# A change to a kernel

A Trainium2 kernel in raw Bass. Each change is traced through the code before it is run; then its result is given, and at the end why.

## The inputs

From the reference program:

~~~python
D_MODEL = 1024
BATCH = 1
SEQ = 256
DEPTH = 1
CHUNK = 64
EPS = 1e-6
D_CONV = D_MODEL
CONV_K = 31
SSM_EXPAND = 2
D_INNER = SSM_EXPAND * D_MODEL
SSM_HEADDIM = 64
SSM_HEADS = D_INNER // SSM_HEADDIM
SSM_GROUPS = 4
SSM_HPG = SSM_HEADS // SSM_GROUPS
SSM_STATE = 128
SSM_CONV_K = 4
N_BRANCHES = 2
IN_GLU = 2 * D_CONV
IN_Z = D_INNER
IN_XBC = D_INNER + 2 * SSM_GROUPS * SSM_STATE
IN_DT = SSM_HEADS
IN_GATE = N_BRANCHES * D_MODEL
D_IN_PROJ = IN_GLU + IN_Z + IN_XBC + IN_DT + IN_GATE
MOE_GROUPS = 8
MOE_EXPERTS_PER_GROUP = 8
N_EXPERTS = MOE_GROUPS * MOE_EXPERTS_PER_GROUP
MOE_TOP_K = 2
D_FF_EXPERT = D_MODEL // 2
MOE_BLOCK = 128
DEPTH_2 = 2
MLA_HEADS = 8
MLA_NOPE = 64
MLA_ROPE = 32
MLA_QK = MLA_NOPE + MLA_ROPE
MLA_V = 64
MLA_Q_RANK = 384
MLA_KV_RANK = 256
ROPE_BASE = 10000.0
Q_BLOCK = 128
GLA_HEADS = 4
GLA_DK = 64
GLA_DV = 128
GLA_GATE_RANK = 16
GLA_TAU = 16.0
GLA_CHUNK = 64
S5_CH = 512
S5_GROUP = 16
S5_GROUPS = S5_CH // S5_GROUP
S5_STATE = 64
def setup_inputs(seed=0):
    out = dict(first_inputs(seed))
    for name, value in second_inputs(seed + 1).items():
        if name != "x":
            out[name + "_2"] = value
    return out
def setup_inputs(seed=0):
    import zlib
    import numpy as np
    out = dict(_drawn_inputs(seed))
    spreads = {}
    factors = {'norm1_g': 7.474,
     'cv_dw_b': 8.0,
     'cv_ln_g': 8.0,
     'cv_ln_b': 8.0,
     'ssm_conv_b': 8.0,
     'd_skip': 99.575,
     'ssm_norm_g': 8.0,
     'b_grp': 8.0,
     'b_er': 7.026,
     'norm1_g_2': 2.864,
     'mla_q_norm_g_2': 8.0,
     'mla_kv_norm_g_2': 8.0,
     'mla_q_head_g_2': 8.0,
     'mla_k_head_g_2': 8.0,
     'gla_b_gate_2': 2.951,
     'gla_out_g_2': 5.898,
     's5_lam_re_2': 64.0,
     's5_lam_im_2': 16.573,
     's5_b_re_2': 31.744,
     's5_b_im_2': 31.768,
     's5_c_re_2': 32.36,
     's5_c_im_2': 32.544,
     's5_log_dt_2': 21.202,
     's5_b_glu_2': 58.622,
     'gate_b_2': 8.0,
     'norm2_g_2': 4.143}
    for name, (base, spread) in spreads.items():
        noise = np.random.default_rng([zlib.crc32(name.encode()), seed]).standard_normal(out[name].shape)
        drawn = base * np.exp(spread * noise) if base else spread * noise
        out[name] = jnp.asarray(drawn.astype(out[name].dtype))
    for name, factor in factors.items():
        out[name] = (out[name] * factor).astype(out[name].dtype)
    return out
~~~

## The kernel

This version passes the check below. Parts that the changes do not touch are left out, as marked.

~~~python
from contextlib import ExitStack
import numpy as np
import concourse.bass as bass
from concourse import mybir
F32 = mybir.dt.float32
I32 = mybir.dt.int32
U32 = mybir.dt.uint32
F32R = mybir.dt.float32r
ALU = mybir.AluOpType
ACT = mybir.ActivationFunctionType
AX = mybir.AxisListType
D = 1024
T = 256
NK = D // 128
NSLOT = 6
NBLK = 80
NEAR = 8
NMORE = NBLK - NEAR
BLKROWS = 32
TAPS = 5
NEXP = 64
EPS = 1e-6
ROUND = 12582912.0
TWO_PI = 6.283185307179586
C1 = 6.28125
C2 = 1.93500518798828125e-3
C3 = 3.0199159819e-7
PAR = [("c", 8), ("bada", 48), ("n1g", 8), ("cw", 248), ("cb", 8), ("lng", 8), ("lnb", 8), ("sw", 96), ("sb", 24),
       ("dtb", 1), ("alog", 1), ("dsk", 16), ("sng", 16), ("n2g", 8), ("fg", 8)]
for _l in range(2):
    PAR += [(f"{_n}{_l}", _w) for _n, _w in (
        ("n1g", 8), ("qng", 3), ("kvg", 2), ("glab", 2), ("gog", 1), ("lre", 16), ("lim", 16), ("ldt", 16),
        ("s5d", 4), ("s5bg", 4), ("gateb", 24), ("n2g", 8))]
CONST = [("ident", 128), ("ones", 128), ("amask", 128), ("lmask", 128), ("before", 128), ("iota", 256), ("upto", 64),
         ("kthr", 8), ("shift", 1), ("m64", 64), ("first", 2), ("id32", 32), ("cos", 32), ("sin", 32), ("index", 1)]
ROWS = [("brt", 72), ("qhg0", 96), ("khg0", 96), ("qhg1", 96), ("khg1", 96)]
def offsets(table):
    at, out = 0, {}
    for name, width in table:
        out[name] = (at, width)
        at += width
    return out, at
# ... lines 43 to 48 stand in the diff
    "mm_pt": ("mm_x", 24), "mm_spread": ("mm_rt", 2), "ginv": ("tail", 24), "mm_q": ("x_turned", 8),
    "cut_high": ("fallen", 32), "cut_low": ("pos", 2), "gate_high": ("nt", 4), "gate_low": ("table", 2), "oc_high": ("logits", 1), "oc_low": ("dst", 2),
    "mid_mean": ("neg", 2), "mid_inverse": ("dv", 2), "out_half": ("group_sum", 2), "demodulated": ("asg", 2), "ff_high": ("high", 16), "ff_low": ("low", 16), "mm_ff": ("mm_tail", 24),
    "angle": ("ada_row", 12), "eb": ("exp", 32), "exped": ("ln1p", 1), "gate_ln": ("n1", 8), "nh": ("silu_c", 1), "w_high": ("silu_c", 9), "gelu": ("silu_c", 23), "glu": ("sg", 8),
    "groot": ("uc_high", 8), "gsq": ("xa", 24), "head_root": ("xt", 24), "mg_high": ("yc_high", 8), "n_high": ("z_high", 8), "hid_high": ("zg", 32),
    "at": ("centred", 8), "bc": ("col", 1), "branch": ("conv", 24), "fraction": ("dt", 1), "gate_in": ("gt", 4),
    "gqk": ("mod", 12), "h_mid": ("mu", 1), "h_out": ("n1_scaled", 8), "uc_sum": ("pads", 2), "head_sum": ("pads", 3), "expert_end0": ("par", 16), "expert_end1": ("x", 16), "expert_end2": ("const", 16), "hid_low": ("rest", 1), "hid_sq": ("taps", 8), "hid_sum": ("cs_parts", 1),
    "inner": ("ut", 8), "ket": ("uc_low", 8), "latent": ("uc_unit", 8), "mg": ("weighed", 32), "mg_low": ("xdt", 8), "n_low": ("y", 16),
    "n_mid": ("yc", 8), "neg_max": ("yc_low", 8), "oa": ("yz", 16), "ob": ("z_low", 8), "oc": ("zn", 16), "nl": ("eps", 2), "w_low": ("eps", 10), "outer": ("eps", 24),
}
class Line:
    def __init__(self, e, sem):
        self.e, self.sem, self.count, self.last = e, sem, {}, None
    def after(self, *results):
        for r in results:
            self.e.wait_ge(*r)
        if not results and self.last is not None:
            self.e.wait_ge(*self.last)
            self.last = None
        return self.e
    def done(self, ins, sem=None):
        sem = self.sem if sem is None else sem
        n = self.count[sem.name] = self.count.get(sem.name, 0) + 1
        ins.then_inc(sem, 1)
        self.last = (sem, n)
        return self.last
class Ring:
    def __init__(self, e, banks, named, emptied):
        self.e, self.banks, self.open, self.named, self.emptied = e, list(banks), set(), named, emptied
    def take(self, name):
        b = next(b for b in self.banks if b not in self.open)
        self.banks.remove(b)
        self.banks.append(b)
        self.open.add(b)
        self.named[name] = b
        if b in self.emptied:
            self.e.wait_ge(*self.emptied.pop(b))
        return b
    def until(self, b, sem, n):
        self.open.discard(b)
        self.emptied[b] = (sem, n)
class Kernel:
    def __init__(self, nc, ctx, a, out):
        self.nc, self.ctx, self.a, self.out = nc, ctx, a, out
        self.sems = {}
        single = [ctx.enter_context(nc.psum_tensor(f"pb{i}", [128, 512], F32)) for i in range(2)]
        self.pair = ctx.enter_context(nc.psum_tensor("pb2", [128, 2, 512], F32))
        self.pb = single + [self.pair[:, i, :] for i in range(2)] + [ctx.enter_context(nc.psum_tensor(f"pb{i}", [128, 512], F32)) for i in range(4, 8)]
        self.h = self.sb("h", [128, NK, T])
        po, pn = offsets(PAR)
        co, cn = offsets(CONST)
        ro, rn = offsets(ROWS)
        self.par_t, self.const_t, self.rows_t = self.sb("par", [128, pn]), self.sb("const", [128, cn]), self.sb("rows", [128, rn])
        self.par = lambda name: self.par_t[:, po[name][0]:po[name][0] + po[name][1]]
        self.con = lambda name: self.const_t[:, co[name][0]:co[name][0] + co[name][1]]
        self.row = lambda name: self.rows_t[:, ro[name][0]:ro[name][0] + ro[name][1]]
        self.mod = self.sb("mod", [128, 48])
        self.gain = self.sb("gain", [128, 16])
        self.misc = self.sb("misc", [128, 256])
        self.tab = self.sb("tab", [128, NMORE + 4], I32)
        with ExitStack() as first:
            self.ring = first.enter_context(nc.sbuf_tensor("ring", [128, NSLOT, 4096], F32))
            self.ar = first.enter_context(nc.sbuf_tensor("ar", [128, 93, 256], F32))
        self.raw = self.sb("raw", [128, 2, 4096], F32R)
        self.parts = self.sb("parts", [128, 4, 4096], F32R)
        self.act = self.sb("act", [128, 80, 256], F32R)
        self.eps = self.misc[:, 0:1]
        self.quarter = self.misc[:, 2:3]
        self.sc = self.misc[:, 8:16]
        self.shift = nc.dram_tensor("shift", (D,), F32, kind="Internal").ap()
        self.held, self.bank = {}, {}
    def sb(self, name, shape, dt=F32):
        return self.ctx.enter_context(self.nc.sbuf_tensor(name, shape, dt))
    def s(self, name):
        name = AFTER[name][0] if name in AFTER else name
        if name not in self.sems:
            self.sems[name] = self.ctx.enter_context(self.nc.semaphore(f"s_{name}"))
        return self.sems[name]
    def at(self, name, n):
        return self.s(name), AFTER[name][1] + n if name in AFTER else n
# ... lines 129 to 170 left out
    at = ADDED[name]
# ... lines 172 to 177 left out
    at, sums = ADDED[name], k.tiles(89, 1)[:, 0, :]
# ... lines 179 to 191 left out
        before = m - 2 if (m - 2) % 4 else m - 3
# ... lines 193 to 204 left out
def root(k, o, r, end, width):
# ... lines 206 to 209 left out
    o.done(o.after().activation(k.tiles(87, 1)[:, 0, :], k.pb[SUMS][:, 0:T], ACT.Sqrt, scale=1.0 / width, bias=k.eps), k.s("root"))
# ... lines 211 to 258 left out
def mixer_sp(k, e):
    a, w_in = k.a, k.a["w_in"]
    e.dma_start(k.par_t[:, :], a["par"]).then_inc(k.s("par"), 16)
# ... lines 262 to 534 left out
def mixer_ac(k, e, o):
    m_ = Mix(k)
    n1, uc, xa, z, g = m_.n1, m_.uc, m_.xa, m_.z, m_.g
    e.wait_ge(*k.at("par", 16))
    e.wait_ge(*k.at("eps", 2))
    o.done(o.after().activation(k.sc, k.par("c"), ACT.Silu), k.s("silu_c"))
# ... lines 541 to 551 left out
    for i in range(8):
        e.wait_ge(*k.at("n1_scaled", i + 1))
        o.done(e.activation(n1[:, i, :], n1[:, i, :], ACT.Identity, bias=k.mod[:, i:i + 1]), k.s("n1"))
# ... lines 555 to 560 left out
    for blk in range(2):
# ... lines 562 to 564 left out
        for i in range(4):
# ... lines 566 to 568 left out
            o.done(e.activation(m_.sg[:, i, :], k.pb[k.bank["b", 4 * blk + i]][:, 0:T], ACT.Sigmoid), k.s("sg"))
    for half in range(2):
        split_high(k, o, 3, half)
    sw = k.par("sw").rearrange("p (m j) -> p m j", j=4)
    for m in range(24):
# ... lines 574 to 580 left out
        acc = k.pb[k.bank["x", m]][:, 0:T]
        o.done(e.activation(m_.xt[:, m % 3, 3:259], acc, ACT.Copy))
        o.done(e.activation(xa[:, m, :], acc, ACT.Identity, scale=sw[:, m, 3:4], bias=k.par("sb")[:, m:m + 1]), k.s("xt"))
# ... lines 584 to 588 left out
    o.done(o.after().activation(m_.ex, m_.ex, ACT.Exp, scale=-1.0))
    o.done(o.after().activation(m_.ea, k.par("alog"), ACT.Exp))
    o.done(o.after().activation(m_.ex, m_.ex, ACT.Ln, bias=1.0), k.s("ln1p"))
    fills = [0]
    def filler():
# ... lines 594 to 598 left out
        acc = k.pb[k.bank["f", n]][:, 0:T]
        if n < 16:
            o.done(e.activation(z[:, n, :], acc, ACT.Silu), k.s("zg"))
        else:
            o.done(e.activation(g[:, n - 16, :], acc, ACT.Sigmoid), k.s("zg"))
# ... lines 604 to 606 left out
    def decay(h):
# ... lines 608 to 612 left out
        o.done(e.activation(lbuf[:, 0:128], bc[:, 0:128], ACT.Relu, scale=-1.0, bias=c0))
        o.done(e.activation(lbuf[:, 128:256], bc[:, 128:256], ACT.Relu, scale=-1.0, bias=cr))
        o.done(e.activation(lbuf[:, 256:384], bc[:, 128:256], ACT.Relu, scale=-1.0, bias=c1), k.s("fallen"))
# ... lines 616 to 657 left out
    for m in range(8):
        e.wait_ge(*k.at("uc_unit", m + 1))
        o.done(e.activation(uc[:, m, :], uc[:, m, :], ACT.Silu, scale=k.par("lng")[:, m:m + 1], bias=k.par("lnb")[:, m:m + 1]))
# ... lines 661 to 700 left out
def mixer_ve(k, e, o):
# ... lines 702 to 709 left out
    def ada_add(blk):
        e.wait_ge(*k.at("ada_columns", blk + 1))
        c0 = 4 * blk
        o.done(o.after().tensor_tensor(k.mod[:, c0:c0 + 4], k.pb[k.bank["mod", blk]][:, 0:4], k.par("bada")[:, c0:c0 + 4], ALU.add), k.s("mod"))
    e.wait_ge(*k.at("par", 16))
    for blk in range(4):
        ada_add(blk)
    o.done(o.after().scalar_tensor_tensor(m_.g1, k.mod[:, 8:16], 1.0, k.par("n1g"), ALU.add, ALU.mult))
# ... lines 718 to 727 left out
    cw = k.par("cw").rearrange("p (m j) -> p m j", j=31)
    taps, ready, made = [0], [0], {}
    def run_taps(n):
        for _ in range(min(n, ready[0] - taps[0])):
# ... lines 732 to 735 left out
            if j == 0:
                made[m] = o.done(e.tensor_scalar(uc[:, m, :], ut[:, m, 0:T], cw[:, m, 0:1], k.par("cb")[:, m:m + 1], ALU.mult, ALU.add))
# ... lines 738 to 755 left out
    sw = k.par("sw").rearrange("p (m j) -> p m j", j=4)
# ... lines 757 to 774 left out
    o.done(o.after().tensor_scalar(dt, k.pb[k.bank["dt", 0]][:, 0:T], k.par("dtb"), None, ALU.add), k.s("dt"))
# ... lines 776 to 806 left out
    def gather(m):
        e.wait_ge(*k.at("mixed", 2 * m + 2))
        t = o.done(e.scalar_tensor_tensor(xa[:, m, :], xa[:, m, :], k.par("dsk")[:, m:m + 1], k.pb[k.bank["y", m]][:, 0:T], ALU.mult, ALU.add), k.s("y"))
# ... lines 810 to 812 left out
    def norm(grp):
# ... lines 814 to 817 left out
        for i in range(4):
            m = 4 * grp + i
            o.done(e.scalar_tensor_tensor(z[:, m, :], z[:, m, :], k.par("sng")[:, m:m + 1], inv, ALU.mult, ALU.mult), k.s("zn"))
# ... lines 821 to 875 left out
    for j in range(8):
        if j == 6:
            yc_low(7)
            o.done(e.scalar_tensor_tensor(g2, k.mod[:, 32:40], 1.0, k.par("n2g"), ALU.add, ALU.mult))
# ... lines 880 to 887 left out
        for n in range(TAIL_GROUPS[j - 1] if j else 0, TAIL_GROUPS[j]):
            acc = k.pb[k.bank["tail", n]][:, 0:T]
            e.wait_ge(*k.at("mm_tail", n + 1))
            m = n % 8
            if n < 8:
                o.done(e.tensor_tensor(m_.yc[:, m, :], acc, g[:, 8 + m, :], ALU.mult), k.s("tail"))
            elif n < 16:
                t = o.done(e.tensor_tensor(m_.tmp[:, m % 2, :], acc, g[:, m, :], ALU.mult), k.s("tail"))
# ... lines 896 to 898 left out
            else:
                t = o.done(e.scalar_tensor_tensor(k.h[:, m, :], acc, k.mod[:, 16 + m:17 + m], k.h[:, m, :], ALU.mult, ALU.add), k.s("tail"))
# ... lines 901 to 913 left out
        self.at, self.f = 0, k.flat(8, 1280)
# ... lines 915 to 950 left out
    where, at = HOMES[n % MATRICES]
# ... lines 952 to 1025 left out
def moe_pe(k, e, emptied):
# ... lines 1027 to 1053 left out
    def count_more(step):
        p = k.pb[more]
        e.wait_ge(*k.at("blocks", step))
        if step == 1:
            e.matmul(p[0:64, 2:5], k.con("upto")[0:64, :], v.nb, start=True, stop=True)
            e.matmul(p[0:64, 5:8], ones[0:64, 0:64], v.nb, start=True, stop=True).then_inc(k.s("counted"), 1)
        elif step == 2:
            e.matmul(p[0:64, 8:9], k.con("upto")[0:64, :], v.pick[:, 0:1], start=True, stop=True)
# ... lines 1062 to 1083 left out
    def quad(q):
# ... lines 1085 to 1100 left out
        for r in range(2):
# ... lines 1102 to 1115 left out
            ring.until(b, *k.at("gated" if r else "silu_h", q + 1))
# ... lines 1117 to 1124 left out
        e.wait_ge(*k.at("gated", q + 1))
# ... lines 1126 to 1149 left out
    for m in range(8):
        emptied[3 + m // 2] = k.at("h_moe", m + 1)
# ... lines 1152 to 1159 left out
def moe_ac(k, e, o):
# ... lines 1161 to 1163 left out
    o.done(o.after().activation(v.root, k.pb[SUMS][:, 0:2], ACT.Sqrt, scale=1.0 / D, bias=k.eps), k.s("root"))
# ... lines 1165 to 1167 left out
    for n in range(4):
        e.wait_ge(*k.at("n2_turned", n + 1))
        o.done(e.activation(v.nt[:, n // 2, 512 * (n % 2):512 * (n % 2) + 512], k.pb[k.bank["nt", n]][:, :], ACT.Identity, scale=v.inv[:, n // 2:n // 2 + 1]), k.s("nt"))
    for tt in range(2):
        e.wait_ge(*k.at("neg", tt + 1))
        o.done(o.after().activation(v.junk[:, tt, :], v.lg[:, tt, 0:8], ACT.Exp, bias=v.neg[:, tt:tt + 1], accum_out=v.ssum[:, tt:tt + 1]), k.s("group_sum"))
# ... lines 1174 to 1191 left out
    for m in range(8):
        e.wait_ge(*k.at("h_moe", m + 1))
# ... lines 1194 to 1196 left out
    o.done(o.after().activation(k.tiles(87, 1)[:, 0, :], k.tiles(89, 1)[:, 0, :], ACT.Sqrt, scale=1.0 / D, bias=k.eps), k.s("root"))
def moe_sum(k, m):
    return k.pb[3 + m // 2][:, 256 * (m % 2):256 * (m % 2) + 256]
def moe_ve(k, e, o):
# ... lines 1201 to 1205 left out
    o.done(e.tensor_tensor(k.misc[:, 20:28], k.par("fg"), k.par("n1g0"), ALU.mult))
    o.done(e.tensor_tensor(squared_gain(k), k.par("fg"), k.par("fg"), ALU.mult))
# ... lines 1208 to 1300 left out
    def quad(q):
# ... lines 1302 to 1335 left out
        o.done(o.after().tensor_tensor(v.hs, v.hs, k.pb[k.bank["h", 2 * q + 1]][:, :], ALU.mult), k.s("gated"))
# ... lines 1337 to 1352 left out
    for m in range(8):
        if m == 4:
            e.wait_ge(*k.at("combined", QUADS))
        t.append(o.done(e.scalar_tensor_tensor(k.h[:, m, :], moe_sum(k, m), k.mod[:, 40 + m:41 + m], k.h[:, m, :], ALU.mult, ALU.add), k.s("h_moe")))
# ... lines 1357 to 1386 left out
UNITS += [(f"gate{m}", (2736 + 128 * m, 3248 + 128 * m) if m % 4 == 0 else None, 128 * (m % 4), 128, "ac") for m in range(24)]
# ... lines 1388 to 1394 left out
    on = UNITS[i][4]
    n = sum(u[4] == on for u in UNITS)
    return f"unit_{on}", l * n + sum(u[4] == on for u in UNITS[:i + 1])
def after_unit(k, e, l, name):
    sem, n = emptied(name, l)
    e.wait_ge(*k.at(sem, n))
class Units:
# ... lines 1402 to 1410 left out
    def upto(self, name):
        self.asked = max(self.asked, AT[name] + 1)
        while self.n <= AT[name]:
            self.n += next(self.parts)
# ... lines 1415 to 1419 left out
PHASES += [(_p, 0) for _p in ("intra", "inside", "ket", "state", "st", "inner", "inner_kept", "outer", "outer_kept", "gsq", "gss", "groot", "ginv", "ob")]
# ... lines 1421 to 1424 left out
def weave(units, main, space, first_branch, settled=False, leading=False):
    units.upto("kpe1")
    for step, tiles in enumerate(TILES):
        if leading:
            units.more(tiles)
        if settled and PHASES[2 * step] == ("head_roots", 1):
            units.more(1)
            units.settle()
# ... lines 1433 to 1436 left out
        if not leading:
            units.more(tiles)
        main(*PHASES[2 * step + 1])
        if settled:
            units.settle()
    units.upto("gate15")
def first_branch_of(step):
    at = sum(FIRST_BRANCH[:step])
    return range(at, at + FIRST_BRANCH[step]) if step >= 0 else range(0)
class Layer:
    def __init__(self, k, l):
# ... lines 1448 to 1452 left out
        self.gate = k.tiles(41, 24)
# ... lines 1454 to 1469 left out
        self.at = k.scratch(17, 512).rearrange("p (b n) -> p b n", b=2)
# ... lines 1471 to 1522 left out
    at, (slot, count) = UNITS[i][2], k.held[l, name]
# ... lines 1524 to 1531 left out
    before = [FRONT[t] for t in range(s) if FRONT_HOME[t] == FRONT_HOME[s]]
# ... lines 1533 to 1561 left out
def layer_sp(k, e, l, slots):
# ... lines 1563 to 1567 left out
        at = AT[name]
# ... lines 1569 to 1571 left out
    def branch(br, i):
        name = BRANCHES[br][0]
        slots.load(e, name, i, [128, 4, 1024], w_tile(a[name][l], 0, 4, 0, 1024), ("mm_branch", 24 * l + 8 * br + 8))
# ... lines 1575 to 1601 left out
def layer_pe(k, e, l, emptied_by):
# ... lines 1603 to 1610 left out
        for i, (name, cols, at, wide, on) in enumerate(UNITS):
# ... lines 1612 to 1659 left out
    units = Units(unit_parts())
    def project(tt, hb, what):
        ts, at = slice(128 * tt, 128 * tt + 128), 4 * l + 2 * tt + hb
# ... lines 1663 to 1710 left out
    def main(phase, i):
# ... lines 1712 to 1733 left out
        elif phase == "exp" and i == 0:
            w = landed("lr_gate", [16, 256])
            after_unit(k, e, l, "lr")
# ... lines 1737 to 1755 left out
        elif phase == "inside":
# ... lines 1757 to 1763 left out
        elif phase == "state":
            db = [mla_ring.take(("d", 2 * l + n)) for n in range(2)]
            e.wait_ge(*k.at("ket", l + 1))
            after_unit(k, e, l, "gv1")
# ... lines 1768 to 1816 left out
    def inputs(u):
        c = u // 2
        after_unit(k, e, l, f"su{c}")
# ... lines 1820 to 1852 left out
    def branch(br, m, ring):
        name, x = BRANCHES[br][0], (v.oa, v.ob, v.oc)[br]
        w, at = None if br == 2 else landed(name, [128, 4, 1024]), 24 * l + 8 * br + m
        e.wait_ge(*k.at(("oa", "ob", "oc")[br], (4 * l + 4, 2 * l + 2, l + 1)[br]))
        b = ring.take(("branch", at))
        if br == 2:
# ... lines 1859 to 1874 left out
    weave(units, main, space, first_branch, leading=True)
# ... lines 1876 to 1878 left out
    for br in (1, 2):
        for m in range(8):
            branch(br, m, wide)
        if br == 1:
            units.upto("gate23")
# ... lines 1884 to 1952 left out
    else:
        o.e.wait_ge(*k.at("mm_unit", NUNIT * (l + 1)))
    for i in range(2):
        o.done(o.e.activation(high[:, 4 * i:4 * i + 4, :], raw[:, 4 * i:4 * i + 4, :], ACT.Copy), k.s("ff_high"))
def ff_low(k, o, l, j):
    raw, (low, high) = ff_raw(k, o.e, l, j), halves(k, j, [8, 512])
    for i in range(2):
        o.e.wait_ge(*k.at("ff_high", 2 * (NSPLIT * l + j) + i + 1))
        o.done(o.e.tensor_tensor(low[:, 4 * i:4 * i + 4, :], raw[:, 4 * i:4 * i + 4, :], high[:, 4 * i:4 * i + 4, :].bitcast(F32), ALU.subtract), k.s("ff_low"))
def space_steps_ac(k, e, o, l, part):
    p = Layer(k, l).p
    if part == 0:
        o.done(o.after().activation(p["st"], k.par(f"ldt{l}"), ACT.Exp), k.s("s5_step"))
    else:
        e.wait_ge(*k.at("s5_r", l + 1))
        o.done(e.activation(p["th"], p["a"], ACT.Tanh, scale=0.5))
        o.done(e.activation(p["s1"], p["r"], ACT.Sin))
        o.done(e.activation(p["sh"], p["r"], ACT.Sin, scale=0.5), k.s("s5_sin"))
def space_steps_ve(k, e, o, l, part):
    p, li = Layer(k, l).p, k.par(f"lim{l}")
    def tt_(to, x, y, op, sem=None):
        o.done(o.after().tensor_tensor(to, x, y, op), sem)
    def ts_(to, x, s1, s2, op0, op1, sem=None):
        o.done(o.after().tensor_scalar(to, x, s1, s2, op0, op1), sem)
    def stt_(to, x, s1, y, op0, op1, sem=None):
        o.done(o.after().scalar_tensor_tensor(to, x, s1, y, op0, op1), sem)
    if part == 0:
        ts_(p["lr"], k.par(f"lre{l}"), -1e-4, None, ALU.min, ALU.bypass)
        e.wait_ge(*k.at("s5_step", l + 1))
        tt_(p["a"], p["lr"], p["st"], ALU.mult)
        tt_(p["b"], li, p["st"], ALU.mult)
        ts_(p["kr"], p["b"], 1.0 / TWO_PI, ROUND, ALU.mult, ALU.add)
        ts_(p["kr"], p["kr"], ROUND, None, ALU.subtract, ALU.bypass)
    elif part == 1:
        stt_(p["r"], p["kr"], -C1, p["b"], ALU.mult, ALU.add)
        stt_(p["r"], p["kr"], -C2, p["r"], ALU.mult, ALU.add)
        stt_(p["r"], p["kr"], -C3, p["r"], ALU.mult, ALU.add)
        ts_(p["r"], p["r"], 3.14159250, -3.14159250, ALU.min, ALU.max, k.s("s5_r"))
    elif part == 2:
        e.wait_ge(*k.at("s5_sin", l + 1))
        ts_(p["dn"], p["th"], -1.0, 1.0, ALU.mult, ALU.add)
        o.done(o.after().reciprocal(p["dn"], p["dn"]))
        stt_(p["e"], p["th"], 2.0, p["dn"], ALU.mult, ALU.mult)
        ts_(p["mag"], p["e"], 1.0, None, ALU.add, ALU.bypass)
        tt_(p["sh"], p["sh"], p["sh"], ALU.mult)
        tt_(p["sh"], p["sh"], p["mag"], ALU.mult)
    elif part == 3:
        stt_(p["re"], p["sh"], -2.0, p["e"], ALU.mult, ALU.add)
        tt_(p["im"], p["s1"], p["mag"], ALU.mult)
        ts_(p["ph"], p["r"], 1.0 / TWO_PI, None, ALU.mult, ALU.bypass, k.s("s5_phase"))
        tt_(p["u"], p["lr"], p["lr"], ALU.mult)
        tt_(p["w"], li, li, ALU.mult)
        tt_(p["m2"], p["u"], p["w"], ALU.add)
        o.done(o.after().reciprocal(p["m2"], p["m2"]))
    elif part == 4:
        tt_(p["u"], p["re"], p["lr"], ALU.mult)
        tt_(p["w"], p["im"], li, ALU.mult)
        tt_(p["cr"], p["u"], p["w"], ALU.add)
        tt_(p["cr"], p["cr"], p["m2"], ALU.mult)
        tt_(p["u"], p["im"], p["lr"], ALU.mult)
        tt_(p["w"], p["re"], li, ALU.mult)
        tt_(p["ci"], p["u"], p["w"], ALU.subtract)
        tt_(p["ci"], p["ci"], p["m2"], ALU.mult)
def layer_ac(k, e, o, l):
    v = Layer(k, l)
    if l:
        root(k, o, ROOT["in1"], "in1", D)
    e.wait_ge(*k.at("n_in", 8 * l + 8))
    def unit_parts():
        for i, (name, cols, at, wide, on) in enumerate(UNITS):
            if on == "ac":
                e.wait_ge(*k.at("mm_unit", NUNIT * l + i + 1))
                acc = k.pb[k.bank["unit", l, i]][:, 0:T]
                if name.startswith("gate"):
# ... lines 2027 to 2033 stand in the diff
                if name == "cq2":
                    for j in range(8):
                        o.done(e.activation(v.fh[:, j, :], v.n[:, j, :], ACT.Copy), k.s("front_high"))
            for s in FRONT_BEHIND.get(name, ()):
                front_high(k, o, l, s)
            yield 1
    units = Units(unit_parts(), behind=1)
    def main(phase, i):
        if phase == "squares":
            o.after()
            after_unit(k, e, l, "cq1")
            for n in range(5):
                o.done(e.activation(v.lsq[:, n, :], v.cq[:, n, :] if n < 3 else v.ckv[:, n - 3, :], ACT.Square), k.s("square"))
        elif phase == "roots":
            e.wait_ge(*k.at("squared_sum", SQ[f"ckv{l}"] + 2))
            e.wait_ge(*k.at("inverse", ROOT[f"cq{l}"]))
            o.done(e.activation(k.tiles(87, 1)[:, 0, :], k.pb[SUMS][:, 0:T], ACT.Sqrt, scale=1.0 / 384, bias=k.eps), k.s("root"))
            o.done(e.activation(v.lroot, k.pb[SUMS][:, T:2 * T], ACT.Sqrt, scale=1.0 / 256, bias=k.eps), k.s("root"))
        elif phase == "head_roots":
            e.wait_ge(*k.at("head_sum", 4 * l + 2 * i + 2))
            for n in range(2):
                o.done(e.activation(v.sm[:, 32 * n + 8:32 * n + 16], v.sm[:, 32 * n:32 * n + 8], ACT.Sqrt, scale=1.0 / 96, bias=k.eps), k.s("head_root"))
        elif phase in ("rope_k", "keep_k"):
            n = 0 if phase == "rope_k" else 1
            for hb in range(2):
                at = 8 * l + 4 * i + 2 * n + hb
                e.wait_ge(*k.at("mm_turn", at + 1))
                p = k.pb[k.bank["qkt", at]][0:96, :].rearrange("p (h n) -> p h n", h=4)
                o.done(e.activation((v.qt, v.kt)[n][0:96, 4 * hb:4 * hb + 4, 128 * i:128 * i + 128], p, ACT.Copy), k.s("qkt"))
        elif phase == "exp":
            nk, at = 128 * (i // 2 + 1), 64 + 16 * (i % 2)
            e.wait_ge(*k.at("neg_max", 4 * l + i + 1))
            for j in range(4):
                x = v.sc[i % 2][:, j, 0:nk]
                o.done(e.activation(x, x, ACT.Exp, bias=v.sm[:, at + j:at + j + 1], accum_out=v.sm[:, at + 4 + j:at + 5 + j]), k.s("exped"))
        elif phase == "turn_p" and i == 0:
            e.wait_ge(*k.at("gate_in", 2 * l + 2))
            o.done(o.after().activation(v.x, v.bc, ACT.Abs))
            o.done(o.after().activation(v.x, v.x, ACT.Exp, scale=-1.0))
            o.done(o.after().activation(v.x, v.x, ACT.Ln, bias=1.0), k.s("gate_ln"))
        elif phase == "mask" and i == 3:
            e.wait_ge(*k.at("bc", l + 1))
            e.wait_ge(*k.at("mm_s", 8 * l + 8))
            o.done(e.activation(v.eb, v.bc, ACT.Exp), k.s("eb"))
            o.done(e.activation(v.enb, v.bc, ACT.Exp, scale=-1.0), k.s("eb"))
            for n in range(2):
# ... lines 2080 to 2085 stand in the diff
            for n in range(2):
                o.done(e.activation(v.gsq[:, 2 * n:2 * n + 2, :], v.ob[:, 2 * n:2 * n + 2, :], ACT.Square), k.s("gsq"))
        elif phase == "groot":
# ... lines 2089 to 2094 stand in the diff
        for q in range(2):
            o.done(e.activation(v.sn[u % 2][:, q, :], k.con("iota"), ACT.Identity, scale=v.p["ph"][:, 2 * u + q:2 * u + q + 1]), k.s("angle"))
    def table(u):
        s, c = v.sn[u % 2], v.cs[u % 2]
        e.wait_ge(*k.at("fraction", 8 * l + u + 1))
        t = o.done(e.activation(c, s, ACT.Abs))
        o.done(o.after(t).activation(s, s, ACT.Sin, scale=6.283185))
        o.done(e.activation(c, c, ACT.Sin, scale=-6.283185, bias=k.quarter), k.s("waves"))
    def gelu(c):
        e.wait_ge(*k.at("s5_y", 4 * l + c + 1))
        o.done(e.activation(v.oc[:, c, :], v.oc[:, c, :], ACT.Gelu_apprx_tanh), k.s("gelu"))
    def space(step, u):
        if step == "make" and u == 1:
            table(0)
        elif step == "demod" and u < 7:
            angle(u + 1)
        elif step == "scan" and u in (2, 4, 6):
            gelu(u // 2 - 1)
        elif step == "out" and u < 7:
            table(u + 1)
# ... lines 2115 to 2121 stand in the diff
                o.done(e.activation(v.sg[:, m, :], k.pb[k.bank["glu", 4 * l + m]][:, 0:T], ACT.Sigmoid, bias=k.par(f"s5bg{l}")[:, m:m + 1]), k.s("glu"))
    e.wait_ge(*k.at("s5_phase", l + 1))
    angle(0)
    weave(units, main, space, lambda step: None, settled=True)
    cut_high(k, o, l, 0)
    e.wait_ge(*k.at("mm_out", 8 * l + 8))
    for m in range(8):
        if m == 7:
            e.wait_ge(*k.at("oc", l + 1))
        o.done(e.activation(v.gate_high[m], v.n[:, m, :], ACT.Copy), k.s("gate_high"))
    cut_high(k, o, l, 1)
    for m in range(4):
        o.done(e.activation(v.oc_high[:, m, :], v.oc[:, m, :], ACT.Copy), k.s("oc_high"))
    cut_high(k, o, l, 2)
    units.upto("gate23")
    ff_high(k, o, l, 0)
    for m in range(8):
        e.wait_ge(*k.at("mg", 16 * l + 8 + m + 1))
        o.done(e.activation(v.mgh[:, m, :], v.mg[:, m, :], ACT.Copy), k.s("mg_high"))
    for j in range(NSPLIT):
        if j == 0:
            ff_high(k, o, l, 1)
        elif j < NSPLIT - 1:
            ff_high(k, o, l, j + 1)
        if l == 0 and j == 11:
            e.wait_ge(*k.at("hid_low", 32))
            for part in range(2):
                space_steps_ac(k, e, o, 1, part)
        for i in range(4):
            m = 4 * j + i
            if j < 2:
                e.wait_ge(*k.at("h_mid", 8 * l + m + 1))
                added_square(k, o, f"mid{l}", m, k.h[:, m, :])
                e.wait_ge(*k.at("n_mid", 8 * l + m + 1))
                o.done(e.activation(v.nh[:, m, :], v.n[:, m, :], ACT.Copy), k.s("n_high"))
            elif j < 10:
                m -= 8
                e.wait_ge(*k.at("mm_ff", 72 * l + 8 + m + 1))
                if m >= 2:
                    e.wait_ge(*k.at("hid_sq", 32 * l + m - 1))
                o.done(e.activation(v.relu[:, m % 2, :], k.pb[k.bank["ff", 72 * l + 8 + m]][:, T:2 * T], ACT.Copy), k.s("relu"))
                for n in ([m - 1] if m else []) + ([31] if m == 31 else []):
                    e.wait_ge(*k.at("hid_sq", 32 * l + n + 1))
                    o.done(e.activation(v.high[n], v.hsq[:, n % 2, :], ACT.Copy), k.s("hid_high"))
            elif j in (13, 17):
                m = 4 * (j // 17) + i
                e.wait_ge(*k.at("mm_ff", 72 * l + (56 if j == 13 else 72) - 3 + i))
                if m >= 2:
                    e.wait_ge(*k.at("h_out", 8 * l + m - 1))
                o.done(e.activation(v.relu[:, m % 2, :], k.pb[k.bank["ff2", 8 * l + m]][:, T:2 * T], ACT.Copy), k.s("out_half"))
                if l:
                    continue
                e.wait_ge(*k.at("h_out", m + 1))
                o.done(e.activation(v.gh[:, m, :], k.h[:, m, :], ACT.Identity, scale=k.par("n1g1")[:, m:m + 1]), k.s("gh"))
                added_square(k, o, "in1", m, k.h[:, m, :])
                if m == 5:
                    root_table(k, o, 3)
    if l:
        for n in range(4):
            if n % 2 == 0:
                e.wait_ge(*k.at("turned_out", n + 1))
                o.done(o.after().activation(out_tile(k, n), k.pb[k.bank["out", n]][:, :], ACT.Copy), k.s("out_ac"))
def out_tile(k, n):
    return k.flat(4 * (n // 2), 1024)[:, 512 * (n % 2):512 * (n % 2) + 512]
def layer_ve(k, e, o, l):
    v = Layer(k, l)
    p = v.p
    inv = inverse(k, o, ROOT[f"in{l}"])
    norm = inv
    if l == 0:
        norm = v.norm
        o.done(o.after().tensor_tensor(norm, final_norm(k), inv, ALU.mult))
    o.after()
    def unit_parts():
        for i, (name, cols, at, wide, on) in enumerate(UNITS):
            if on == "ve":
                e.wait_ge(*k.at("mm_unit", NUNIT * l + i + 1))
                to, _ = unit_place(v, name)
                acc = k.pb[k.bank["unit", l, i]]
                if i < NLEAD:
                    o.done(e.tensor_tensor(to, acc[:, 0:T], norm, ALU.mult), k.s("unit_ve"))
                else:
                    o.done(e.tensor_copy(to, acc[0:16, 0:T] if name == "lr" else acc[:, 0:wide]), k.s("unit_ve"))
            yield 1
    units = Units(unit_parts(), behind=1)
    units.upto("cq0")
# ... lines 2208 to 2211 left out
    units.upto("cq1")
# ... lines 2213 to 2238 left out
    def main(phase, i):
        if phase == "latent":
# ... lines 2241 to 2245 left out
            after_unit(k, e, l, "ckv1")
            o.after()
            for n in range(3):
                o.done(e.scalar_tensor_tensor(v.cq[:, n, :], v.cq[:, n, :], k.par(f"qng{l}")[:, n:n + 1], inv, ALU.mult, ALU.mult), k.s("latent"))
            for n in range(2):
                o.done(e.scalar_tensor_tensor(v.ckv[:, n, :], v.ckv[:, n, :], k.par(f"kvg{l}")[:, n:n + 1], v.linv, ALU.mult, ALU.mult), k.s("latent"))
# ... lines 2252 to 2298 left out
        elif phase == "prob":
# ... lines 2300 to 2304 left out
            if i == 0:
                e.wait_ge(*k.at("mm_gate", l + 1))
                b = k.pb[k.bank["gate_in", l]]
                for n in range(2):
                    o.done(e.tensor_scalar(v.bc[:, n, :], b[:, 256 * n:256 * n + 256], k.par(f"glab{l}")[:, n:n + 1], None, ALU.add), k.s("gate_in"))
        elif phase == "exp" and i == 3:
            after_unit(k, e, l, "gr2")
# ... lines 2312 to 2334 left out
        elif phase == "inside":
# ... lines 2336 to 2370 left out
        elif phase == "ob":
            for n in range(2):
                hs = slice(2 * n, 2 * n + 2)
                e.wait_ge(*k.at("mm_spread", 2 * l + n + 1))
                o.done(e.scalar_tensor_tensor(v.ob[:, hs, :].rearrange("p h n -> p (h n)"), v.gr[:, hs, :].rearrange("p h n -> p (h n)"), k.par(f"gog{l}"),
                                              k.pb[k.bank["spread", 2 * l + n]][:, :], ALU.mult, ALU.mult), k.s("ob"))
    def fraction(u):
        s, c = v.sn[u % 2], v.cs[u % 2]
        e.wait_ge(*k.at("angle", 2 * (8 * l + u + 1)))
        o.done(o.after().tensor_scalar(c, s, ROUND, ROUND, ALU.add, ALU.subtract))
        o.done(o.after().tensor_tensor(s, s, c, ALU.subtract), k.s("fraction"))
    def demodulate(u):
        s, c = v.sn[u % 2], v.cs[u % 2]
        e.wait_ge(*k.at("mm_in", 8 * l + u + 1))
        e.wait_ge(*k.at("waves", 8 * l + u + 1))
        if u or l:
            e.wait_ge(*k.at("mm_out", 8 * l + u))
        o.after()
        vr, vi = k.pair[:, :, 0:256], k.pair[:, :, 256:512]
        o.done(e.tensor_tensor(v.pr, vr, c, ALU.mult))
        t1 = o.done(e.tensor_tensor(v.sx, vi, s, ALU.mult))
        o.done(e.tensor_tensor(v.pi, vi, c, ALU.mult))
        t2 = o.done(e.tensor_tensor(v.sy, vr, s, ALU.mult), k.s("demodulated"))
        o.done(o.after(t1).tensor_tensor(v.pr, v.pr, v.sx, ALU.add))
        o.done(o.after(t2).tensor_tensor(v.pi, v.pi, v.sy, ALU.subtract))
    def scan(u):
        s, c = v.sn[u % 2], v.cs[u % 2]
        o.after()
        done = []
        for z, w in ((v.sx, v.pr), (v.sy, v.pi)):
            for q in range(2):
                mg = p["mag"][:, 2 * u + q:2 * u + q + 1].to_broadcast([128, 256])
                t = o.done(e.tensor_tensor_scan(z[:, q, :], mg, w[:, q, :], 0.0, ALU.mult, ALU.add))
            done.append(t)
        if u == 6:
            keep_o(3)
        t1 = o.done(o.after(done[0]).tensor_tensor(v.pr, v.sx, c, ALU.mult))
        t2 = o.done(o.after(done[1]).scalar_tensor_tensor(v.pi, v.sy, -1.0, s, ALU.mult, ALU.mult))
        o.done(o.after(t1).tensor_tensor(v.sx, v.sx, s, ALU.mult))
        o.done(o.after(t2).tensor_tensor(v.sy, v.sy, c, ALU.mult), k.s("scanned"))
    def s5_y(g):
        e.wait_ge(*k.at("mm_out", 8 * l + 2 * g + 2))
        o.done(e.scalar_tensor_tensor(v.oc[:, g, :], v.su[:, g, :], k.par(f"s5d{l}")[:, g:g + 1], k.pb[4][:, 0:T], ALU.mult, ALU.add), k.s("s5_y"))
    def space(step, u):
        if step == "make" and u == 0:
            front_low(k, o, l, 1)
            front_low(k, o, l, 2)
            fraction(0)
            if l == 0:
                for m in range(8):
                    o.done(e.scalar_tensor_tensor(k.h[:, m, :], k.h[:, m, :], k.par("fg")[:, m:m + 1], final_norm(k), ALU.mult, ALU.mult), k.s("h_final"))
            front_low(k, o, l, 3)
            front_low(k, o, l, 4)
        elif step == "demod":
            if u in (2, 4, 6):
                s5_y(u // 2 - 1)
            demodulate(u)
        elif step == "scan":
            scan(u)
            if u < 7:
                fraction(u + 1)
        elif step == "last" and u == 0:
            s5_y(3)
        elif step == "last" and u == 2:
            e.wait_ge(*k.at("glu", 4 * l + 4))
            o.done(o.after().tensor_tensor(v.oc, v.oc, v.sg, ALU.mult), k.s("oc"))
    e.wait_ge(*k.at("s5_bc", 320 * (l + 1)))
    crb, cib = (p[n].unsqueeze(2).to_broadcast([128, 16, 32]) for n in ("cr", "ci"))
    wide = [b.rearrange("p q n -> p (q n)").rearrange("p (s n) -> p s n", s=16) for b in (v.pr, v.pi, v.sx)]
    o.done(o.after().tensor_tensor(wide[0], v.ct[1], cib, ALU.mult))
    o.done(e.tensor_tensor(wide[1], v.ct[0], cib, ALU.mult))
    t1 = o.done(e.tensor_tensor(wide[2], v.ct[1], crb, ALU.mult))
    t2 = o.done(e.tensor_tensor(v.ct[0], v.ct[0], crb, ALU.mult))
    o.done(o.after(t1).scalar_tensor_tensor(v.ct[1], wide[1], -1.0, wide[2], ALU.mult, ALU.subtract), k.s("s5_c"))
    o.done(o.after(t2).tensor_tensor(v.ct[0], v.ct[0], wide[0], ALU.subtract), k.s("s5_c"))
    def branch(br, m):
# ... lines 2447 to 2453 stand in the diff
            t = o.done(e.tensor_tensor(v.tmp[:, m % 2, :], acc, g, ALU.mult), k.s("branch"))
            o.done(o.after(t).tensor_tensor(v.mg[:, m, :], v.mg[:, m, :], v.tmp[:, m % 2, :], ALU.add), k.s("mg"))
    def first_branch(step):
        for m in first_branch_of(step - 1):
            branch(0, m)
    weave(units, main, space, first_branch)
    first_branch(len(TILES))
    def mg_low(m):
        e.wait_ge(*k.at("mg_high", 8 * l + m + 1))
        o.done(e.tensor_tensor(v.mgl[:, m, :], v.mg[:, m, :], v.mgh[:, m, :].bitcast(F32), ALU.subtract), k.s("mg_low"))
    cut_low(k, o, l, 0)
    after_unit(k, e, l, "gate15")
    for m in range(8):
        e.wait_ge(*k.at("gate_high", 8 * l + m + 1))
        o.done(e.tensor_tensor(v.gate_low[:, m, :], v.n[:, m, :], v.gate_high[m].bitcast(F32), ALU.subtract), k.s("gate_low"))
    for m in range(8):
        branch(1, m)
    cut_low(k, o, l, 1)
    for m in range(4):
        e.wait_ge(*k.at("oc_high", 4 * l + m + 1))
        o.done(e.tensor_tensor(v.oc_low[:, m, :], v.oc[:, m, :], v.oc_high[:, m, :].bitcast(F32), ALU.subtract), k.s("oc_low"))
    cut_low(k, o, l, 2)
    units.upto("gate23")
    ff_low(k, o, l, 0)
    for m in range(8):
        branch(2, m)
        if m:
            mg_low(m - 1)
    mg_low(7)
    def hid_low(m):
        e.wait_ge(*k.at("hid_high", 32 * l + m + 1))
        return o.done(e.tensor_tensor(v.low[m], v.hsq[:, m % 2, :], v.high[m].bitcast(F32), ALU.subtract), k.s("hid_low"))
    def n_low(m):
        e.wait_ge(*k.at("n_high", 8 * l + m + 1))
        o.done(e.tensor_tensor(v.nl[:, m, :], v.n[:, m, :], v.nh[:, m, :].bitcast(F32), ALU.subtract), k.s("n_low"))
    low_done = [None, None]
    for j in range(NSPLIT):
        if j == 0:
            ff_low(k, o, l, 1)
        elif j == 2:
            n_low(7)
            add_square(k, o, f"mid{l}", 7)
            ff_low(k, o, l, 3)
        elif j < NSPLIT - 1:
            if j == 4:
                inv = inverse_square(k, o, l)
            ff_low(k, o, l, j + 1)
        if l == 0 and j == 11:
            for part in range(5):
                space_steps_ve(k, e, o, 1, part)
        for i in range(4):
            m = 4 * j + i
            if j < 2:
                e.wait_ge(*k.at("mm_ff", 72 * l + m + 1))
                t = o.done(e.tensor_tensor(k.h[:, m, :], k.pb[k.bank["ff", 72 * l + m]][:, 0:T], k.h[:, m, :], ALU.add), k.s("h_mid"))
                o.done(o.after(t).tensor_scalar(v.n[:, m, :], k.h[:, m, :], k.par(f"n2g{l}")[:, m:m + 1], None, ALU.mult), k.s("n_mid"))
                if m:
                    n_low(m - 1)
                if m > 1:
                    add_square(k, o, f"mid{l}", m - 1)
            elif j < 10:
                m -= 8
                e.wait_ge(*k.at("relu", 32 * l + m + 1))
                x = v.relu[:, m % 2, :]
                t = o.done(e.tensor_tensor(x, k.pb[k.bank["ff", 72 * l + 8 + m]][:, 0:T], x, ALU.add), k.s("hid_sum"))
                if m:
                    low_done[(m - 1) % 2] = hid_low(m - 1)
                if m >= 2:
                    o.after(low_done[m % 2])
                o.done(o.after(t).scalar_tensor_tensor(v.hsq[:, m % 2, :], x, 0.0, x, ALU.max, ALU.mult), k.s("hid_sq"))
                if m == 31:
                    hid_low(31)
            elif j in (13, 17):
                m = 4 * (j // 17) + i
                e.wait_ge(*k.at("out_half", 8 * l + m + 1))
# ... lines 2529 to 2541 left out
def layer_po(k, e, l):
    v = Layer(k, l)
    e.wait_ge(*(k.at("mm_ff", 72) if l else k.at("h_moe", 1)))
    e.memset(k.flat(57, 2048), 0.0).then_inc(k.s("s5_zero"), 1)
    e.wait_ge(*k.at("s5_zero", l + 1))
    for i, part in enumerate(("re", "im")):
        sb, sc = k.a[f"s5b_{part}{l}"], k.a[f"s5c_{part}{l}"]
        for par in range(2):
            for q in range(4):
                p0 = 32 * q + 16 * par
                e.dma_start(v.bt[i][p0:p0 + 16, :, 64 * par:64 * par + 64], sb.rearrange("(t q) i p -> q i t p", q=8)[2 * q + par]).then_inc(k.s("s5_bc"), 16)
            e.dma_start(v.ct[i][64 * par:64 * par + 64, :, 16 * par:16 * par + 16], sc.rearrange("(s g) p i -> g p s i", g=2)[par]).then_inc(k.s("s5_bc"), 16)
# ... lines 2554 to 2599 left out
def lay_out(i):
# ... lines 2601 to 2609 left out
    for l in range(2):
        j = {n[:-2]: v[l] for n, v in i.items() if n.endswith("_2")}
        cols |= {f"n1g{l}": fm(j["norm1_g"]), f"qng{l}": fm(j["mla_q_norm_g"]), f"kvg{l}": fm(j["mla_kv_norm_g"]),
                 f"glab{l}": fm(j["gla_b_gate"]), f"gog{l}": fm(j["gla_out_g"]), f"lre{l}": fm(j["s5_lam_re"]),
                 f"lim{l}": fm(j["s5_lam_im"]), f"ldt{l}": fm(np.repeat(j["s5_log_dt"], 64)), f"s5d{l}": fm(j["s5_d"]),
                 f"s5bg{l}": fm(j["s5_b_glu"]), f"gateb{l}": fm(j["gate_b"]), f"n2g{l}": fm(j["norm2_g"])}
# ... lines 2616 to 2620 left out
    for name, (at, width) in offsets(PAR)[0].items():
        table[:cols[name].shape[0], at:at + width] = cols[name]
    line = np.zeros((1, sum(w for _, w in ROWS)), np.float32)
    for name, (at, width) in offsets(ROWS)[0].items():
        line[0, at:at + width] = rows[name]
    out |= {"par": table, "rows": line, "const": constants(), "xT": np.ascontiguousarray(i["x"][0].T),
# ... lines 2627 to 2634 left out
def constants():
# ... lines 2636 to 2641 left out
    made = {"ident": p == q, "ones": np.ones((128, 128)), "amask": np.where(q <= p, 0.0, -3.0e38), "lmask": q >= p,
            "before": p < q, "iota": np.broadcast_to(np.arange(256), (128, 256)), "upto": (p <= q)[:, 0:64],
# ... lines 2644 to 2661 left out
~~~

## The check

Each version is built for the chip and then run in the instruction-level simulator with its race detector on. The run must end, and the outputs must be finite and agree with the reference within bounds. A version can fail by a data race, a semaphore race, a deadlock, NaN or inf, wrong values, a read of memory that it has not written, or a refusal by the build. The simulator fills memory that was never written with NaN and refuses most reads of bytes that still belong to an earlier tile.

## Change 1, to the kernel above

~~~diff
--- before.py
+++ after.py
@@ -43,6 +43,7 @@
 AFTER = {
     "last_low": ("ex", 2), "squares_added": ("lg", 3),
     "front_high": ("counted", 4), "front_low": ("blocks", 3), "unit_high": ("n2_turned", 4), "unit_low": ("w_rt", 16),
+    "sigmoids": ("h_moe", 8),
     "gss": ("hg", 9), "st": ("logits_turned", 1), "mm_state": ("place", 2),
     "mm_branch": ("ada_columns", 12), "mm_gate": ("ada_rows", 12), "mm_glu": ("cb", 4), "mm_in": ("cs_row", 16), "mm_inner": ("dt_turned", 1),
     "mm_intra": ("mean_sum", 1), "mm_ket": ("mixed", 32), "mm_kv": ("mm_a", 8), "mm_o": ("mm_b", 8), "mm_out": ("mm_dt", 1), "mm_outer": ("mm_f", 32),
@@ -2027,7 +2028,7 @@
                     m = int(name[4:])
                     if m >= 16:
                         e.wait_ge(*k.at("branch", 24 * l + 8))
-                    o.done(e.activation(v.gate[:, m % 16, :], acc, ACT.Sigmoid, bias=k.par(f"gateb{l}")[:, m:m + 1]), k.s("unit_ac"))
+                    o.done(e.activation(v.gate[:, m % 16, :], acc, ACT.Sigmoid if m >= 16 else ACT.Identity, bias=k.par(f"gateb{l}")[:, m:m + 1]), k.s("unit_ac"))
                 else:
                     to, func = unit_place(v, name)
                     o.done(e.activation(to, acc, func), k.s("unit_ac"))
@@ -2080,6 +2081,8 @@
                 for c in range(4):
                     s = slice(64 * c, 64 * c + 64)
                     o.done(e.activation(v.ke[:, n, s], v.bc[:, n, s], ACT.Exp, scale=-1.0, bias=v.bc[:, n, 64 * c + 63:64 * c + 64]), k.s("eb"))
+        elif phase == "inside":
+            gate_group(0)
         elif phase == "gsq":
             e.wait_ge(*k.at("outer", 2 * l + 2))
             e.wait_ge(*k.at("mm_pt", 6 * l + 6))
@@ -2089,6 +2092,10 @@
             e.wait_ge(*k.at("mm_o", 4 * l + 4))
             e.wait_ge(*k.at("gss", l + 1))
             o.done(e.activation(v.groot, k.pb[k.bank["gss", l]][:, 0:T], ACT.Sqrt, scale=1.0 / 128, bias=k.eps), k.s("groot"))
+    def gate_group(br):
+        units.upto(f"gate{8 * br + 7}")
+        x = v.gate[:, 8 * br:8 * br + 8, :]
+        o.done(o.after().activation(x, x, ACT.Sigmoid), k.s("sigmoids"))
     def angle(u):
         if u >= 2:
             e.wait_ge(*k.at("scanned", 8 * l + u - 1))
@@ -2115,7 +2122,7 @@
         elif step == "last" and u == 1:
             gelu(3)
         elif step == "last" and u == 2:
-            units.upto("gate15")
+            gate_group(1)
             e.wait_ge(*k.at("scanned", 8 * l + 8))
             for m in range(4):
                 e.wait_ge(*k.at("mm_glu", 4 * l + m + 1))
@@ -2447,7 +2454,10 @@
         at = 24 * l + 8 * br + m
         acc, g = k.pb[k.bank["branch", at]][:, 0:T], v.gate[:, (8 * br + m) % 16, :]
         e.wait_ge(*k.at("mm_branch", at + 1))
-        after_unit(k, e, l, f"gate{8 * br + m}")
+        if br < 2:
+            e.wait_ge(*k.at("sigmoids", 2 * l + br + 1))
+        else:
+            after_unit(k, e, l, f"gate{8 * br + m}")
         if br == 0:
             o.done(e.tensor_tensor(v.mg[:, m, :], acc, g, ALU.mult), k.s("branch"))
         else:
~~~

### Trace

1. The diff, in order.
 - `AFTER` gains `"sigmoids": ("h_moe", 8)`: the name shares the semaphore of `h_moe`, offset 8.
 - The unit copy of gates 0 to 15 becomes `ACT.Identity` with the same bias. Gates 16 to 23 keep `Sigmoid`. Buffers: `v.gate[:, m % 16, :]` and the unit's PSUM bank.
 - ScalarE's `main` gets `elif phase == "inside": gate_group(0)`.
 - `gate_group(br)` is new: `units.upto`, then an in-place `Sigmoid` over eight tiles of `v.gate`, incrementing `sigmoids`.
 - At `last`, u = 2, `units.upto("gate15")` becomes `gate_group(1)`.
 - VectorE's `branch` waits on `sigmoids` at `2 * l + br + 1` for br 0 and 1. br 2 keeps `after_unit`.

2. Semaphore arithmetic. `at("sigmoids", n)` gives `AFTER[name][1] + n`, that is 8 + n on `s_h_moe`. VectorE increments `h_moe` in `for m in range(8)`, eight times. No other printed entry of `AFTER` names `h_moe`. ScalarE adds one per `gate_group`: layer 0 reaches 9 and 10, layer 1 reaches 11 and 12. VectorE waits for 8 + 0 + 0 + 1 = 9, 10, then 8 + 2 + 0 + 1 = 11, 12. The targets match.

3. Can the increments of two engines mix? An early ScalarE increment would spoil `h_moe` waits such as `emptied[3 + m // 2] = k.at("h_moe", m + 1)`. ScalarE passes `for m in range(8): e.wait_ge(*k.at("h_moe", m + 1))` in `moe_ac` before any layer code, so its first increment comes after all eight of VectorE's. Waits at 1 to 8 can therefore be met only by VectorE's increments, and 9 to 12 only by ScalarE's. `layer_po` waits for `h_moe` at 1 and stays valid.

4. `Line.done` records `self.last = (sem, n)`, where n is ScalarE's own count. After the first `gate_group`, `last` is (`s_h_moe`, 1), while the true value after completion is 9. An argument-less `o.after()` taken directly afterwards would wait for 1, which is already met. Does such a call depend on it?
 After `gate_group(0)` the printed ScalarE work is unit copies, `table`, `gelu`, `gsq` and `groot`. Each calls `o.done` with another semaphore, which replaces `last`; `table` uses `o.after(t)` with an explicit result. After `gate_group(1)` come the four `glu` activations, which replace it again. The next empty `after()` belonging to this change is in `gate_group(1)`, after a `table` call and `gelu(3)`. None of those instructions reads `v.gate`. The record is weak, but no printed user leans on it.

5. The read inside `gate_group`: `o.done(o.after().activation(x, x, ACT.Sigmoid), ...)` reads what ScalarE itself wrote. The Trainium skill's PSUM page says the ScalarE queue is strict FIFO, yet issue order alone does not make a result visible, so a wait is needed. `units.upto("gate7")` runs the generator through gate7, so the writes of tiles 0 to 7 are all issued. If gate7 was last, `last` is its `unit_ac` count, which covers every earlier unit copy.
 If gate7 came earlier, `last` belongs to a later ScalarE instruction, and completion of a later instruction in a strict FIFO covers the earlier ones. If `last` is `None`, an earlier empty `after()` already waited past them.

6. One exception is worth testing: a `last` that is itself weak. `front_high` maps to `("counted", 4)`, and `counted` is incremented by TensorE, so a `front_high` as the last instruction would leave a wait met too early. `FRONT_BEHIND` is left out. However, VectorE calls `front_low` 1 to 4 at `space("make", 0)`, the first space step, so the matching high halves are due by then. ScalarE's `table(0)` follows at `make`, u = 1, and `eb` at `mask`, i = 3, precedes `inside`. For br = 1, `gelu(3)` at `last`, u = 1, precedes it; its base `silu_c` is incremented by ScalarE in the printed code, so that count is true. No weak `last` shows.

7. Write after read on `v.gate`. Gates 16 to 23 land in tiles 0 to 7 after `e.wait_ge(*k.at("branch", 24 * l + 8))`. VectorE produces those eight `branch` increments only after waiting for `sigmoids` 9 (layer 0) or 11 (layer 1), so the in-place sigmoid of tiles 0 to 7 is complete before the overwrite. Tiles 8 to 15 are sigmoided by `gate_group(1)` and read by `branch(1, m)` after 10 or 12. Middle trip, br = 1, m = 3: index (8 + 3) % 16 = 11, within `8:16`. Last trip of br 2, m = 7: index 23 % 16 = 7, guarded by `after_unit` on gate23.

8. Legality and values. The operand is `[128, 8, 256]` fp32 in SBUF, 2048 elements per partition, on `k.tiles(41, 24)`. The ScalarE page allows 64K free elements in SBUF, and input and output have identical access patterns. `Identity` with a `[128, 1]` bias gives acc + b, then `Sigmoid` gives the old function with the sum stored in fp32 first. Who reads the raw logits? Only `branch` is printed as reading the gate tiles, and it now waits for the sigmoid. The ACT table is another set, but loads are inserted by the compiler, per the same page.

9. Deadlock at `inside`. ScalarE may now block on `mm_unit` for units through gate7 earlier than before. TensorE runs `weave` with `leading=True`, so it calls `units.more(tiles)` ahead of the same step's main phases, while ScalarE is built with `behind=1`. `TILES`, `FIRST_BRANCH` and `Units.more` are left out, so whether gate7 is issued by then cannot be counted.
 From the printed side, `inside` comes after `mask`, and ScalarE has already given `eb`, which the GLA phases need. TensorE's `state` needs `ket` from VectorE. No printed TensorE line waits for `sigmoids` itself; bank release by VectorE's `branch` is one indirect path.

10. The other direction: VectorE in `branch(0, m)` now waits for `gate_group(0)` whole. TensorE's branch 0 itself waits for `oa` at `4 * l + 4`, all four attention outputs, so branch 0 belongs near the end of the MLA phases, around `intra` and `inside`. `first_branch_of(step - 1)` delays VectorE by another step. ScalarE needs `bc` and `mm_s` before `inside`; a VectorE branch placed before `bc` would close a cycle, but no printed line places it there.
 For br = 1, VectorE issues `branch(1, m)` only after `weave`, and ScalarE issues `gate_group(1)` before `glu`, which VectorE's `last`, u = 2 already awaits. No cycle arises there.

11. Name binding: `gate_group` is defined after `main` and before `weave` is called, so the closure resolves. `PHASES` holds `("inside", 0)` once, so one increment per layer per group stands.

12. Weighing. The riskiest new access is the in-place sigmoid of tiles 0 to 7, ordered by `o.after()` before it and by `sigmoids` 9 and 11 after it; both hold on the printed lines. The remaining risk is a deadlock from the hidden schedule at `inside`, or a weak `last` from a hidden `front_high`. Neither follows from a printed line. The forecast is that the version will pass.

Verdict before the run: it passes the check (chance of passing: 71 in 100).

### Result

The version passed the check. It also gave the right result on a Trainium2 chip.

## Why change 1 passed

A near version failed with a data race:

~~~text
RaceCondition: Single-core race (core 0)
WRITE(ar) without proper synchronization with prior op WRITE(ar) that updates s_expert2 to 32, but this WRITE only waited on s_expert2 >= 16. The prior op is SDMA packets on HWDGE queue of SP (qSPDynamicHW) engines 0,1,2,3,4,5,6,7,8,9,10,11,12,13,14,15 (#55 on engine 0).
Prior Instruction I-151 :  SP DMACopy out=[dt.float32@ar_set+15616:[[23808, 128], [1, 2048]]] in=[dt.float32@in_w1_set+2097152:[[4096, 128], [1, 2048]]] queue=qSPDynamicHW mode=Copy oob_is_err=True cce_op=AluOpType.bypass single_packet=False ant_dge_precooked=True  update:S[s_expert2]+=16
[cut]
~~~

From that version to this one:

~~~diff
--- before.py
+++ after.py
@@ -44,5 +44,5 @@
     "last_low": ("ex", 2), "squares_added": ("lg", 3),
     "front_high": ("counted", 4), "front_low": ("blocks", 3), "unit_high": ("n2_turned", 4), "unit_low": ("w_rt", 16),
-    "gated": ("h_moe", 8),
+    "sigmoids": ("h_moe", 8),
     "gss": ("hg", 9), "st": ("logits_turned", 1), "mm_state": ("place", 2),
     "mm_branch": ("ada_columns", 12), "mm_gate": ("ada_rows", 12), "mm_glu": ("cb", 4), "mm_in": ("cs_row", 16), "mm_inner": ("dt_turned", 1),
@@ -2096,5 +2096,5 @@
         units.upto(f"gate{8 * br + 7}")
         x = v.gate[:, 8 * br:8 * br + 8, :]
-        o.done(o.after().activation(x, x, ACT.Sigmoid), k.s("gated"))
+        o.done(o.after().activation(x, x, ACT.Sigmoid), k.s("sigmoids"))
     def angle(u):
         if u >= 2:
@@ -2456,5 +2456,5 @@
         e.wait_ge(*k.at("mm_branch", at + 1))
         if br < 2:
-            e.wait_ge(*k.at("gated", 2 * l + br + 1))
+            e.wait_ge(*k.at("sigmoids", 2 * l + br + 1))
         else:
             after_unit(k, e, l, f"gate{8 * br + m}")
~~~

The easiest break is the borrowed counter. `"sigmoids": ("h_moe", 8)` puts the new increments on the semaphore of `h_moe`, so waits for its first eight values hold only if those eight come from `h_moe`. They do: `moe_ac` runs `e.wait_ge(*k.at("h_moe", m + 1))` for all eight before any `sigmoids` increment, and `sigmoids` then counts 9 to 12, the values waited for.

The near version differs only in the name. `gated` already exists: `moe_ve` ends a quad's product with `k.s("gated")`, and `moe_pe` waits `k.at("gated", q + 1)`. Under `"gated": ("h_moe", 8)` those MoE increments land on `h_moe` too. The first one satisfies `k.at("h_moe", 1)`, the wait in `layer_po` for layer 0, while expert weights are still arriving. Likely the unnamed write is its `e.memset(k.flat(57, 2048), 0.0)`: if tiles of 256 lie in `ar`, it spans elements 14592 to 16639, and the DMA of `I-151` starts at 15616. The wait then carries only an early load, `s_expert2 >= 16`, not 32. The message is cut before the later instruction.

The rule comes from the code: `s(name)` redirects every user of a name in `AFTER`, old users included. The chip run of this version also gave the right result; no chip run of the near version is shown.

The trace in hindsight. Steps 2 and 3 decided it: the 8 + n arithmetic, and `moe_ac` waiting for all eight `h_moe` before any `sigmoids`; step 3 also named `layer_po`'s wait for 1. What is missing is a check that the name was new; the near version fails on exactly that. Step 6 (order of `front_high`) and step 9 (whether gate7 is issued by `inside`) rested on left-out lines; step 11 counted `PHASES` from a partly left-out list. The result settles that the simulated run neither stalled nor raced there, and the chip run that it ended with right values.

To carry over. When a change adds a name to a table that redirects semaphores, search the whole kernel for earlier uses of that name, and check that the borrowed semaphore's own low waits cannot be met by any increment made under the new name.
